# A change to a kernel

A Trainium2 kernel in raw Bass. Each change is traced through the code before it is run; then its result is given, and at the end why.

## The inputs

From the reference program:

~~~python
D_MODEL = 1024
BATCH = 1
SEQ = 256
DEPTH = 2
GRID_W = 64
HEAD_DIM = 64
NA_HEADS = (D_MODEL // 2) // HEAD_DIM
GQA_Q_HEADS = (D_MODEL // 2) // HEAD_DIM
GQA_KV_HEADS = GQA_Q_HEADS // 4
NA_KH_MAX = 8
NA_KW = 16
ROPE_THETA = 10000.0
Q_BLOCK = 128
NA_WIDTH = NA_HEADS * HEAD_DIM
GQA_WIDTH = GQA_Q_HEADS * HEAD_DIM
KV_WIDTH = GQA_KV_HEADS * HEAD_DIM
MIX_WIDTH = NA_WIDTH + GQA_WIDTH
IN_SPLITS = [NA_WIDTH, NA_WIDTH, NA_WIDTH, GQA_WIDTH, KV_WIDTH, KV_WIDTH]
IN_WIDTH = sum(IN_SPLITS)
IN_SPLIT_POINTS = [int(p) for p in np.cumsum(IN_SPLITS)[:-1]]
MEM_LEN = 256
MEM_HEADS = 4
MEM_HEAD_DIM = 128
MEM_WIDTH = MEM_HEADS * MEM_HEAD_DIM
D_FF = ((8 * D_MODEL // 3 + 127) // 128) * 128
CONV_W = 3
EPS = 1e-6
NEG_INF = -1e30
SSD_HEADS = 16
SSD_HEAD_DIM = 64
SSD_WIDTH = SSD_HEADS * SSD_HEAD_DIM
SSD_GROUPS = 4
SSD_STATE = 128
CONV_K = 4
SSD_CHUNK = 128
CONV_DIM = SSD_WIDTH + 2 * SSD_GROUPS * SSD_STATE
ATT_HEADS = 16
ATT_HEAD_DIM = 64
BAND_BLOCK = 128
def setup_inputs(seed=0):
    out = dict(first_inputs(seed))
    for name, value in second_inputs(seed + 1).items():
        if name != "x":
            out[name + "_2"] = value
    return out
def setup_inputs(seed=0):
    import zlib
    import numpy as np
    out = dict(_drawn_inputs(seed))
    spreads = {}
    factors = {'norm_mix': 4.271,
     'gqa_q_norm': 8.0,
     'gqa_k_norm': 8.0,
     'norm_mem_q': 8.0,
     'norm_mem_kv': 7.56,
     'ffn1_norm_2': 4.058,
     'd_skip_2': 37.256,
     'ssd_norm_2': 12.816,
     'q_norm_2': 22.08,
     'k_norm_2': 77.141,
     'ffn2_norm_2': 5.913,
     'conv_b_2': 3.253,
     'dt_bias_2': 2.711,
     'a_log_2': 3.3}
    for name, (base, spread) in spreads.items():
        noise = np.random.default_rng([zlib.crc32(name.encode()), seed]).standard_normal(out[name].shape)
        drawn = base * np.exp(spread * noise) if base else spread * noise
        out[name] = __import__('jax').numpy.asarray(drawn.astype(out[name].dtype))
    for name, factor in factors.items():
        out[name] = (out[name] * factor).astype(out[name].dtype)
    return out
~~~

## The kernel

This version passes the check below. Parts that the changes do not touch are left out, as marked.

~~~python
from contextlib import ExitStack
import numpy as np
import concourse.bass as bass
from concourse import mybir
F32 = mybir.dt.float32
FR = mybir.dt.float32r
I32 = mybir.dt.int32
ALU = mybir.AluOpType
ACT = mybir.ActivationFunctionType
AX = mybir.AxisListType
DEPTH = 2
S = 256
# ... lines 13 to 37 left out
    def then_inc(self, sig, *keys):
        sig.n += sig.step
        for k in keys:
            sig.at[k] = sig.n
        if self.ins is not None:
            self.ins.then_inc(sig.sem, sig.step)
class Queue:
# ... lines 45 to 56 left out
    def mm(self, o, l, r, first, last, share=False):
        return Issued(self.eng and self.eng.matmul(o, l, r, start=first, stop=last, skip_group_check=share))
    def turn(self, o, i, ident):
        return Issued(self.eng and self.eng.transpose(o, i, ident))
    def act(self, f, o, i, scale=1.0, bias=0.0, acc=None):
        if self.eng is None:
            return Issued(None)
        if f is ACT.Copy:
            return Issued(self.eng.activation(o, i, f, scale=scale))
        if acc is None:
            return Issued(self.eng.activation(o, i, f, bias=bias, scale=scale))
        return Issued(self.eng.activation(o, i, f, bias=bias, scale=scale, accum_out=acc))
# ... lines 69 to 99 left out
def build(nc, x, mem, wts, wdt, bias, par, cst, gf, out):
    with ExitStack() as ctx:
# ... lines 102 to 111 left out
        TMP = sb("TMP", [128, 5144])
# ... lines 113 to 137 left out
        hi, ahi, squared, aout, exped, ready = (
            signal(n) for n in ("hi", "ahi", "squared", "aout", "exped", "ready"))
# ... lines 140 to 149 left out
        WHOLE = tuple(range(7))
        WT, SCB, TRB, OB, STB = (0, 1, 2), (3, 4), (5,), (6,), (7,)
# ... lines 152 to 158 left out
        def bank(key):
            return PS[BANK[key]]
# ... lines 161 to 169 left out
            if side and m >= 14:
                return HH[:, m - 14, :], HL[:, m - 14, :]
            return GH[:, m, :], GL[:, m, :]
        def G2(side, m):
            if side and m >= 14:
                a, b = HH[:, m - 14:m - 12, :], HL[:, m - 14:m - 12, :]
            else:
                a, b = GH[:, m:m + 2, :], GL[:, m:m + 2, :]
            return a.rearrange("p k s -> p (k s)"), b.rearrange("p k s -> p (k s)")
        def src_t(i):
            return TMP[:, i % 2 * 512:i % 2 * 512 + 512]
        def exp_t(a, i):
            if a[0] == "dil":
                return TMP[:, 1024 + i % 4 * 384:1408 + i % 4 * 384]
# ... lines 184 to 191 stand in the diff
            return TMP[:, 4608 + t * 128:4736 + t * 128]
        def rot_tmp(t):
            return TMP[:, 4864 + t * 128:4992 + t * 128]
        def rot_sq(t):
            return SQ.rearrange("p k s -> p (k s)")[:, t * 512:t * 512 + 512]
        def band_t(i):
            return TMP[:, 3584 + i % 6 * 256:3840 + i % 6 * 256]
        def sq_t(i):
            return TMP[:, i % 4 * 256:i % 4 * 256 + 256]
        def dec_t(h):
            return TMP[:, 1024 + h % 4 * 512:1536 + h % 4 * 512]
        def yn_t(m):
            return band_t(m)
        def conv_t(i):
            return TMP[:, i % 8 * 520:i % 8 * 520 + 520]
# ... lines 207 to 209 left out
        def sq_wide(t):
            return TMP[:, t * 512:t * 512 + 512]
        def y_sq(m):
            return sq_t(m)
        def junk(i):
            return TMP[:, 3072 + i % 2 * 512:3584 + i % 2 * 512]
        def gate_t(t):
            return TMP[:, t * 512:t * 512 + 512]
        def pair_t(n):
            o = (1024, 1536, 2048, 2560, 4096, 4608)[n // 2 % 6] + n % 2 * 256
            return TMP[:, o:o + 256]
        def xs_t(k):
            return M[:, 6144 + k * 256:6400 + k * 256]
        def xs_pair(q):
            return M[:, 6144 + q * 512:6656 + q * 512]
# ... lines 225 to 231 stand in the diff
        def place(j):
            return j if j < 4 else j + 8 if j < 8 else j - 4
        SSD_RATE = 1.5
        def turn_at(n):
            return 0 if n <= 2 else 1 if n <= 4 else 2
        TAPPED = [7, 7, 8, 8, 9, 10, 10, 11, 12, 12, 13, 13, 14, 15, 16, 17, 18, 19] + [d + 1 for d in range(18, 2 * FF)]
        def taps_at(n):
            return [d for d in range(2 * FF) if TAPPED[d] == n]
        def pair_at(n, u, lag):
            return [p for p in range(FF) if TAPPED[2 * p + u] == n - lag]
        LAG = 8
        def pair_in(n, lag):
            return [(n - lag) // 2] if (n - lag) % 2 == 0 and 0 <= (n - lag) // 2 < FF else []
        GF = M[:, 0:1024]
        MEMT = TMP[:, 0:2048].rearrange("p (t d) -> p t d", t=2)
# ... lines 247 to 250 left out
        SCL = SM[:, 580:644].rearrange("p (t n) -> p t n", t=2)
# ... lines 252 to 258 left out
        DT, EA, ADT = smc(852, 32), smc(884, 16), smc(900, 32)
# ... lines 260 to 279 left out
        def na_heads(L):
            hs = []
            for h in range(8):
                p0, m = 64 * (h % 2), h // 2
                hs.append(dict(q=[NQ[p0:p0 + 64, m, t * 128:t * 128 + 128] for t in range(2)],
                               k=[NK[p0:p0 + 64, m, :]] * 2, scale=[SCN[:, t:t + 1] for t in range(2)],
                               bias=BIAS[:, h, :], v=[V1[:, t, h * 64:h * 64 + 64] for t in range(2)], dst=m,
                               q_by=(aout, ("nq", L, m)), k_by=(dout, ("nk", L, m)), v_by=("v", L),
                               scale_by=("scn", L)))
            return hs
        def gqa_heads(L):
            hs = []
            for h in range(8):
                g, m = h % 2, h // 2
                p0 = 64 * g
                hs.append(dict(q=[GQ[p0:p0 + 64, m, t * 128:t * 128 + 128] for t in range(2)],
# ... lines 296 to 298 left out
                               q_by=(aout, ("gqt", L, m // 2)), k_by=(aout, ("gkt", L)), v_by=("gkv", L),
                               scale_by=("scq", L)))
            return hs
        def mem_heads(L):
            hs = []
            for h in range(4):
                hs.append(dict(q=[MQ[:, h, t * 128:t * 128 + 128] for t in range(2)], k=[MK[:, h, :]] * 2,
                               scale=[SCM[:, t:t + 1] for t in range(2)], bias=None,
                               v=[MV[:, t, h * 128:h * 128 + 128] for t in range(2)], dst=h,
                               q_by=(aout, ("mq", L, h)), k_by=(aout, ("mk", L, h)), v_by=("mv", L),
                               scale_by=("scm", L)))
            return hs
        def dil_heads(L):
            hs = []
            for h in range(16):
                p0, m = 64 * (h % 2), h // 2
                hs.append(dict(q=[Q2[p0:p0 + 64, m, t * 128:t * 128 + 128] for t in range(2)],
# ... lines 316 to 319 left out
                               q_by=(aout, ("qkt", L, 0 if m < 4 else 3, m % 4 // 2)),
                               k_by=(aout, ("qkt", L, 1 + m // 4, m % 4 // 2)), v_by=("v2", L, h // 8),
# ... lines 322 to 326 left out
        def pe_program(e):
            holds, order, at = {}, list(range(8)), [0]
            def take(key, allowed):
                b = next(x for x in order if x in allowed)
                order.remove(b)
                order.append(b)
                old = holds.get(b)
                for by in (aout, dout, alo, xnew, made, joined):
                    if old in by.at:
                        e.wait_ge(by, old)
                holds[b], BANK[key] = key, b
                return PS[b]
            def low_of(key):
                return glo if key[0] == "g" else alo
            def turn_x(st, c, by, allowed=WHOLE):
                for k in (4 * c, 4 * c + 2):
                    ps = take(("xt", st, k // 2), allowed)
                    for i in range(4):
                        t, f = i % 2, k + i // 2
                        e.wait_ge(*by(c, t))
                        src = X[:, t, f * 128:f * 128 + 128]
                        m = e.turn(ps[:, i * 128:i * 128 + 128], src, ident)
                    m.then_inc(turned, ("xt", st, k // 2))
            def tm_wide(key, acts, ncol, allowed=WHOLE):
                ps = [take((key, t), allowed)[:, 0:ncol] for t in range(2)]
                for i, (ah, al, made_by) in enumerate(acts):
# ... lines 353 to 357 left out
                    at[0] += ncol // 128
                    for t in range(2):
                        e.mm(ps[t], t_cols(ah, t), wh, i == 0, False)
                        e.mm(ps[t], t_cols(ah, t), wl, False, False)
                        m = e.mm(ps[t], t_cols(al, t), wh, False, last)
                        done = [(key, t)] if last else []
                        if t == 1 and at[0] % 8 == 0:
                            done.append(("half", h))
                        if done:
                            m.then_inc(tile, *done)
                    HALF[key] = HALF[key, i] = h
                    yield
            def fm_four(keys, acts, st, by, allowed=WHOLE, over=None):
                ps = [take(k, allowed)[:, 0:S] for k in keys]
                HALF[keys[0], 0] = at[0] // 8
# ... lines 373 to 379 stand in the diff
                            ah, al, made_by = acts[i]
                            h, o = at[0] // 8, at[0] % 8 * 128
                            e.wait_ge(lo, "first" if at[0] < 4 else h)
                            e.wait_ge(low_of(made_by), made_by)
                            wh, wl = WH[:, h % HS, o:o + 128], WL[:, h % HS, o:o + 128]
                            e.mm(ps[n], wh, ah, i == 0, False)
                            e.mm(ps[n], wh, al, False, False)
                            m = e.mm(ps[n], wl, ah, False, i == 7)
                            at[0] += 1
                            done = [keys[n]] if i == 7 else []
                            if at[0] % 8 == 0:
                                done.append(("half", h))
                            if done:
                                m.then_inc(tile, *done)
                        HALF[keys[n]] = h
            def fm_tile(key, acts, allowed=WHOLE):
                ps = take(key, allowed)[:, 0:S]
                for i, (ah, al, made_by) in enumerate(acts):
# ... lines 398 to 402 left out
                    e.mm(ps, wh, ah, i == 0, False)
                    e.mm(ps, wh, al, False, False)
                    m = e.mm(ps, wl, ah, False, last)
# ... lines 406 to 412 left out
            def step_halves(ps, both, ah, made_by, first, last):
# ... lines 414 to 416 left out
                e.mm(ps[:, :], WH[:, h % HS, o:o + 128], both, first, False)
                m = e.mm(ps[:, 0:S], WL[:, h % HS, o:o + 128], ah, False, last)
                at[0] += 1
                return h, m
            def fm_halves(key, acts, xs, allowed=WHOLE):
                ps = take(key, allowed)
# ... lines 423 to 431 left out
            def fm_four_halves(keys, acts, xs, st, by):
                ps = [take(k, WHOLE + STB) for k in keys]
                HALF[keys[0], 0] = at[0] // 8
                for part in range(2):
                    for n in range(4):
                        if part == 0 and n == 2:
                            turn_x(st, 1, by, WHOLE + STB)
# ... lines 439 to 449 left out
            def put_over(key, cols, allowed=WHOLE):
                ps = take(key, allowed)
# ... lines 452 to 454 left out
            def rms_over(st, allowed=WHOLE):
                e.wait_ge(small, ("rx", st))
                put_over(("rb", st), [RX[:, t:t + 1].to_broadcast([128, 128]) for t in range(2)], allowed)
            def residual(name, acts, st=None, allowed=WHOLE, late=None, first=None):
                for c in range(2):
                    for i, _ in enumerate(tm_wide((name, c), acts, 512, allowed if c or first is None else first)):
                        if c == 1 and st is not None and i == turn_at(len(acts)):
                            turn_x(st, 0, lambda c, t: (xnew, (name, c, t)), allowed)
# ... lines 463 to 466 left out
                for _ in gen:
                    pass
            def attention(a, heads, widths, fill, rates, two=True, prep=None):
                n, rate = len(heads) // 2, iter(rates)
                def scores(i):
                    ps = []
                    for j in (2 * i, 2 * i + 1):
                        ps.append(take((a, "s", j), SCB[j % 2:j % 2 + 1]))
                        e.wait_ge(*heads[j]["q_by"])
                        e.wait_ge(*heads[j]["k_by"])
                    for t in range(2):
                        for u in range(2):
                            h = heads[2 * i + u]
                            m = e.mm(ps[u][:, keys_of(widths, t)], h["q"][t], h["k"][t], True, True)
# ... lines 481 to 487 stand in the diff
                    else:
                        blocks = [(0, 0), (128, 128), (256, 256)]
                    for d, s in blocks:
                        m = e.turn(ps[:, d:d + 128], exp_t(a, j)[:, s:s + 128], ident)
                    m.then_inc(turned, (a, j))
                def weigh(i):
                    if two:
# ... lines 495 to 512 stand in the diff
                        scores(i)
                    if i == 0:
                        yield
                    for u in range(2):
                        if i >= 1:
                            turn_probs(2 * i - 2 + u)
# ... lines 519 to 526 stand in the diff
                    e.mm(PS[7][:, 0:256], SQ[:, 0, 0:128], SQ[:, 0, :], True, True)
            def block1(L):
                side = 1 if L else 0
                mix = acts_of(("mix", L), side)
                mkv = acts_of(("mkv", L), 1 - side)
                if L == 0:
                    e.wait_ge(made, "zeros")
                    occupy(4)
                    e.wait_ge(id_in, 0)
                    turn_x(("mix", 0), 0, lambda c, t: (x_in[c], 0))
                    occupy(6)
                    fm_four([("nq", 0, m) for m in range(4)], mix, ("mix", 0), lambda c, t: (x_in[c], 0))
                    e.wait_ge(cst_in, 0)
                else:
                    fm_four([("nq", L, m) for m in range(4)], mix, ("mix", L), lambda c, t: (xnew, (("down", 0), c, t)))
# ... lines 542 to 544 left out
                if L == 0:
                    for k in range(0, KD, 2):
                        ps = take(("memt", k // 2), WHOLE)
                        for i in range(4):
                            t, f = i % 2, k + i // 2
                            e.wait_ge(made, ("mem", t))
                            m = e.turn(ps[:, i * 128:i * 128 + 128], MEMT[:, t, f * 128:f * 128 + 128], ident)
                        m.then_inc(turned, ("memt", k // 2))
                def turn_queries(q):
                    ps = take(("gqt", L, q), WT + STB)
# ... lines 555 to 559 left out
                def turn_keys():
                    ps = take(("gkt", L), WT)
# ... lines 562 to 565 left out
                def others():
                    yield from tm_wide(("v", L), mix, 512, WT + STB)
                    for m in range(2, 4):
                        fm_tile(("nk", L, m), mix, WT + STB)
                        yield
                    for i, _ in enumerate(tm_wide(("gkv", L), mix, 256, WT + STB)):
                        if i % 4 == 3:
                            yield
                    for i, _ in enumerate(tm_wide(("gq", L), mix, 512, WT + STB)):
                        if i % 2 == 1:
                            yield
                    fm_tile(("mk", L, 0), mkv, WT + STB)
                    yield
                    fm_tile(("mk", L, 1), mkv, WT + STB)
# ... lines 580 to 583 left out
                fm_tile(("mk", L, 2), mkv, WT + STB)
                fm_tile(("mk", L, 3), mkv, WT + STB)
# ... lines 586 to 588 left out
                def onward():
                    acts = [(GH[:, m, :], GL[:, m, :], (("na", L), m)) for m in range(4)]
                    yield from residual(("wo1", L), acts, allowed=WT + STB)
                    acts = [(GH[:, m, :], GL[:, m, :], (("gqa", L), m)) for m in range(4, 8)]
                    yield from residual(("wo2", L), acts, ("mq", L), WHOLE + STB, first=WT + STB)
# ... lines 594 to 598 left out
                fm_four([("mq", L, m) for m in range(4)], mq, ("mq", L), lambda c, t: (xnew, (("wo2", L), c, t)),
                        WHOLE + STB)
                def values():
                    yield from tm_wide(("mv", L), mkv, 512, WT)
                    acts = [(GH[:, m, :], GL[:, m, :], (("mem", L), m)) for m in range(2)]
                    yield from residual(("mo1", L), acts, allowed=WT)
                fill = Steps(values())
                run(attention(("mem", L), mem_heads(L), [256, 256], fill, MEM_RATES, two=False))
                fill.rest()
                acts = [(GH[:, m, :], GL[:, m, :], (("mem", L), m)) for m in range(2, 4)]
                run(residual(("mo2", L), acts, ("ffn", L), WHOLE + STB))
                ffn, whole = acts_of(("ffn", L), 0), acts_of(("wffn", L), 1)
                fm_four([("up", L, n) for n in range(4)], ffn, ("ffn", L), lambda c, t: (xnew, (("mo2", L), c, t)),
                        WHOLE + STB, WHOLE + STB)
                for n in range(4, 2 * FF):
                    fm_tile(("up", L, n), ffn if n < 7 else whole, WHOLE + STB)
                acts = [(*G(1, m), ("g", L, m)) for m in range(FF)]
                run(residual(("down", L), acts, ("mix", 1) if L == 0 else ("f1", 0)))
            def swiglu(f, L, side, by, st=None):
                acts, xs = acts_of((f, L), side), halves_of(side)
                fm_four_halves([(f, L, "t", n) for n in range(4)], acts, xs, (f, L), by)
                spread_at = 5 if f == "f1" and L == 0 else 4
                for n in range(4, 2 * FF):
                    if n == spread_at:
                        rms_over((f, L), WHOLE + STB)
                    fm_halves((f, L, "t", n), acts, xs, WHOLE + STB)
                acts = [(*G(side, m), (f, L, "g", m)) for m in range(FF)]
                run(residual((f, L, "down"), acts, st))
            def block2(L):
# ... lines 628 to 633 left out
                def turn_qk(b, q, allowed):
                    ps = take(("qkt", L, b, q), allowed)
                    if b in (1, 2):
                        e.wait_ge(scaled, ("k2", L, b, q))
                    else:
                        e.wait_ge(aout, ("qk", L, b))
# ... lines 640 to 643 left out
                def dt_raw():
                    ps = take(("dt", L), (6, 7))
                    e.wait_ge(made, ("wdl", L))
                    for k, (ah, al, _) in enumerate(mix):
                        wh, wl = WDH[:, k * 16:k * 16 + 16], WDL[:, k * 16:k * 16 + 16]
                        o = ps[0:16, 0:S]
                        e.mm(o, wh, ah, k == 0, False)
                        e.mm(o, wh, al, False, False)
                        m = e.mm(o, wl, ah, False, k == KD - 1)
                    m.then_inc(ssd, ("dt", L))
                def dt_turn():
                    ps = take(("dtt", L), (6, 7))
                    e.wait_ge(aout, ("dt", L))
# ... lines 657 to 660 left out
                def dt_sums():
                    ps = take(("cum", L), (0, 1))
                    e.wait_ge(small, ("adt", L))
                    for t in range(2):
                        e.mm(ps[:, t * 16:t * 16 + 16], cc(C_CA, 128), ADT[:, t * 16:t * 16 + 16], True, True)
                    e.mm(ps[:, 32:48], cc(C_CA + 127, 1).to_broadcast([128, 128]), ADT[:, 0:16], True,
                         True).then_inc(ssd, ("cum", L))
                    ps = take(("cumt", L), (0, 1))
                    for t in range(2):
                        for o in (0, 32):
                            m = e.mm(ps[o:o + 16, t * 128:t * 128 + 128], ADT[:, t * 16:t * 16 + 16], cc(C_CA, 128), True,
                                     True)
                    m.then_inc(ssd, ("cumt", L))
                for i, _ in enumerate(tm_wide(("qk", L, 0), mix, 512, (0, 1, 2, 3, 4, 5))):
                    if i == 1:
                        turn_x(("mix2", L), 1, lambda c, t: (xnew, (("f1", L, "down"), c, t)), WHOLE + STB)
# ... lines 677 to 696 left out
                def others():
# ... lines 698 to 701 left out
                    acts = [(GH[:, m, :], GL[:, m, :], (("dil", L), m)) for m in range(8)]
                    yield from residual(("wa", L), acts, allowed=WT + STB)
                def prepared():
                    for b in range(4):
                        ps = take(("xd", L, b), (0, 1) if b < 3 else STB)
# ... lines 707 to 713 left out
                    for g in range(4):
                        ps = take(("cb", L, g), STB)
                        e.wait_ge(ready, ("xc", L, 12 + g))
                        e.mm(ps[:, 0:256], XC[:, 8 + g, 0:128], XC[:, 12 + g, :], True, True)
                        e.mm(ps[:, 256:384], XC[:, 8 + g, 128:256], XC[:, 12 + g, 128:256], True, True).then_inc(
# ... lines 719 to 721 left out
                dilated = attention(("dil", L), dil_heads(L), [128, 256], fill, DIL_RATES, prep=Steps(prepared()))
# ... lines 723 to 730 left out
                def decay(h):
                    ps = take(("dec", L, h), (4, 5))
                    e.wait_ge(made, "head")
                    e.wait_ge(dout, ("cumt", L))
                    e.mm(ps[:, 0:256], HEAD[:, h:h + 1].to_broadcast([128, 128]), CUM, True, True).then_inc(
                        ssd, ("dec", L, h))
                def y_sums(g):
                    if g % 2 == 0:
                        take(("ys", L, g // 2), (3, 6))
                    ps = bank(("ys", L, g // 2))
                    for q in range(2):
                        m_ = 2 * g + q
                        e.wait_ge(squared, ("y", L, m_))
                        for t in range(2):
                            m = e.mm(ps[:, t * 2 + g % 2:t * 2 + g % 2 + 1],
# ... lines 746 to 752 left out
                def y_pair(p):
                    ob = take(("y", L, p), (3, 6))
                    e.wait_ge(dout, ("xd", L, 3))
                    os = [ob[64 * u:64 * u + 64, 0:256] for u in range(2)]
                    for u in range(2):
                        h = 2 * p + u
                        e.wait_ge(made, ("mask", L, h))
                        e.mm(os[u], XD[:, 0, h * 64:h * 64 + 64], dec_t(h)[:, 0:256], True, False)
                    for u in range(2):
                        h = 2 * p + u
                        m = e.mm(os[u][:, 128:256], XD[:, 1, h * 64:h * 64 + 64], dec_t(h)[:, 256:384], False, True)
# ... lines 764 to 794 left out
        def act_program(e):
# ... lines 796 to 798 left out
            def highs_to(n):
                while e.half <= n:
# ... lines 801 to 804 left out
                    e.act(ACT.Copy, WH[:, h % HS, :], RAW[:, h % RAWS, :]).then_inc(hi, h)
                    e.half += 1
            def high_x(st, k, gain, side):
                e.wait_ge(turned, ("xt", st, k // 2))
                e.act(ACT.Copy, H(side, k), bank(("xt", st, k // 2))[:, k % 2 * 256:k % 2 * 256 + 256],
                      scale=gain).then_inc(ahi, (st, k))
            def squares(st, c, by, gained=False):
# ... lines 812 to 815 left out
                for t in range(2):
                    e.wait_ge(*by(c, t))
# ... lines 818 to 844 left out
            def copies_x(st):
                for q in range(4):
                    e.wait_ge(alo, (st, 2 * q + 1))
                    e.act(ACT.Copy, xs_pair(q), bank(("xt", st, q))[:, :]).then_inc(aout, ("xt", st, q))
            def high_whole(st, k, gain, side):
                e.wait_ge(wider if st[0] == "wffn" else widened, (st, k // 2))
                e.act(ACT.Copy, H(side, k), xs_t(k), scale=gain).then_inc(ahi, (st, k))
# ... lines 852 to 858 left out
            def out(dst, key, scale=1.0):
                highs(key)
                e.wait_ge(tile, key)
                e.act(ACT.Copy, dst, bank(key)[:, 0:S], scale=scale).then_inc(aout, key)
            def values_out(key, dst, c0, rx_by):
                e.wait_ge(small, rx_by)
                for t in range(2):
                    e.wait_ge(tile, (key, t))
                    i = e.act(ACT.Copy, dst[:, t, c0:c0 + 512], bank((key, t))[:, :], scale=RX[:, t:t + 1])
                    if t == 0:
                        i.then_inc(aout, (key, 0))
                    else:
                        i.then_inc(aout, (key, 1), key)
            def attention(a, heads, widths, fill, rates, two=True, prep=None):
                n, rate = len(heads) // 2, iter(rates)
                tot = 512 if widths[0] == 256 else 384
                def exps(j):
                    h = heads[j]
                    biased = h["bias"] is not None
                    nm, den = smc(520 + 4 * (j % 4), 2), smc(522 + 4 * (j % 4), 2)
                    if j >= 4:
                        e.wait_ge(turned, (a, j - 4))
                    e.wait_ge(small, (a, "max", j))
                    src = src_t(j) if biased else bank((a, "s", j))
                    for t in range(2):
                        sl = keys_of(widths, t)
                        m = e.act(ACT.Exp, exp_t(a, j)[:, sl], src[:, sl], scale=1.0 if biased else h["scale"][t],
                                  bias=nm[:, t:t + 1], acc=den[:, t:t + 1])
                        if t == 0:
                            m.then_inc(exped, (a, j, 0))
                    if biased:
                        m.then_inc(exped, (a, j))
# ... lines 891 to 900 stand in the diff
                        d = heads[2 * i]["dst"]
                        e.act(ACT.Copy, GH[:, d, :], bank((a, "o", i))[:, 0:256]).then_inc(ahi, (a, d))
                        return
                    for j in (2 * i, 2 * i + 1):
                        d = heads[j]["dst"]
# ... lines 906 to 914 stand in the diff
                        probs(2 * i - 1)
                    if i < n:
                        exps(2 * i)
                    if i >= 1 and short and not both:
                        probs(2 * i - 1)
                    if i < n:
                        exps(2 * i + 1)
                    if i == 0:
                        yield
                    fill.beat(next(rate))
                    if i >= 1 and not short and not both:
                        probs(2 * i - 1)
                    fill.beat(next(rate))
                    fill.beat(next(rate))
# ... lines 929 to 935 stand in the diff
                if L == 0:
                    for k in range(4):
                        high_x(("mix", 0), k, col(P_MIX + k), 0)
                        if k == 1:
                            e.wait_ge(first_in, 0)
                            e.act(ACT.Copy, WH[:, 0, 0:512], RAW[:, 0, 0:512]).then_inc(hi, "first")
                    e.wait_ge(raw[0], 0)
                    e.act(ACT.Copy, WH[:, 0, 512:1024], RAW[:, 0, 512:1024]).then_inc(hi, 0)
                    e.half = 1
                    highs_to(1)
                    for c in range(2):
                        squares(("mix", 0), c, lambda c, t: (x_in[c], 0))
                    highs_to(2)
                    for k in range(4, 8):
                        high_x(("mix", 0), k, col(P_MIX + k), 0)
                    highs_to(4)
                    e.wait_ge(mem_in, 0)
                    for t in range(2):
                        for c in range(2):
                            e.wait_ge(squared)
                            e.act(ACT.Square, junk(c), MEMT[:, t, c * 512:c * 512 + 512],
                                  acc=SS[:, 8 + 2 * t + c:9 + 2 * t + c]).then_inc(squared, ("mem", c, t))
# ... lines 958 to 963 left out
                if L == 0:
                    for k in range(0, KD, 2):
                        e.wait_ge(turned, ("memt", k // 2))
                        e.act(ACT.Copy, MEMX[:, k:k + 2, :].rearrange("p k s -> p (k s)"),
                              bank(("memt", k // 2))[:, :]).then_inc(aout, ("memt", k // 2))
                e.wait_ge(par_in, 0)
                def keys_out():
                    for t in range(2):
# ... lines 972 to 974 left out
                        i = e.act(ACT.Copy, V1[:, t, 512:640], bank(key)[:, 128:256], scale=RX[:, t:t + 1])
                        if t == 0:
                            i.then_inc(aout, key)
                        else:
                            i.then_inc(aout, key, ("gkv", L))
# ... lines 980 to 984 left out
                def memory_key(m):
                    key = ("mk", L, m)
                    e.wait_ge(tile, key)
                    e.act(ACT.Copy, MK[:, m, :], bank(key)[:, 0:S]).then_inc(aout, key)
                def rotated_queries(q):
                    key = ("gqt", L, q)
                    e.wait_ge(turned, key)
                    e.act(ACT.Copy, GQ[:, 2 * q:2 * q + 2, :].rearrange("p m s -> p (m s)"),
                          bank(key)[:, :]).then_inc(aout, key)
                def rotated_keys():
                    key = ("gkt", L)
                    e.wait_ge(turned, key)
                    e.act(ACT.Copy, GK, bank(key)[:, 0:S]).then_inc(aout, key)
                def memory(k):
                    e.act(ACT.Copy, H(1 - side, k), MEMX[:, k, :], scale=col(pb + P_MKV + k)).then_inc(
                        ahi, (("mkv", L), k))
                def others():
# ... lines 1002 to 1009 left out
                    e.wait_ge(aout)
# ... lines 1011 to 1055 left out
                def values():
# ... lines 1057 to 1061 left out
                    for t in range(2):
                        e.wait_ge(tile, (("mv", L), t))
                        i = e.act(ACT.Copy, MV[:, t, :], bank((("mv", L), t))[:, :])
                        if t == 0:
                            i.then_inc(aout, (("mv", L), 0))
                        else:
                            i.then_inc(aout, (("mv", L), 1), ("mv", L))
# ... lines 1069 to 1072 left out
                run(attention(("mem", L), mem_heads(L), [256, 256], fill, MEM_RATES, two=False))
                fill.rest()
                run(residual(("mo2", L), 2, ("ffn", L), lambda k: col(pb + P_FFN + k), 0))
                rest_of_x(("ffn", L), lambda k: col(pb + P_FFN + k), 0, ("up", L, 0))
# ... lines 1077 to 1094 left out
                def high(p):
                    e.wait_ge(made, ("gv", L, p))
                    e.act(ACT.Copy, G(1, p)[0], conv_c(2 * p + 1)).then_inc(ahi, ("g", L, p))
                highs(("up", L, 0))
                copies_x(("ffn", L))
                for n in range(2 * FF + 5):
# ... lines 1101 to 1105 left out
                    for p in pair_at(n, 1, 2):
                        high(p)
# ... lines 1108 to 1117 left out
            def swiglu(f, L, side, gain, then=(), final=False):
                def rest(n):
# ... lines 1120 to 1123 left out
                    e.act(ACT.Copy, pair_t(n), bank(key)[:, S:2 * S]).then_inc(aout, key)
# ... lines 1125 to 1127 left out
                def high(p):
                    e.wait_ge(made, (f, L, "h", p))
                    e.act(ACT.Copy, G(side, p)[0], pair_t(2 * p + 1)).then_inc(ahi, (f, L, "g", p))
# ... lines 1131 to 1135 left out
                for n in range(2 * FF + LAG):
# ... lines 1137 to 1140 left out
                    for p in pair_in(n, 6):
                        high(p)
# ... lines 1143 to 1147 left out
            def block2(L):
# ... lines 1149 to 1157 left out
                e.act(ACT.Copy, WDH[:, :], WD[:, :]).then_inc(ready, ("wdh", L))
                def raw_out(b):
                    for t in range(2):
# ... lines 1161 to 1165 left out
                        i = e.act(ACT.Copy, raw_t(b, t), bank(key)[:, :])
                        if t == 0:
                            i.then_inc(aout, key)
                        else:
                            i.then_inc(aout, key, ("qk", L, b))
                def features(b, q):
# ... lines 1172 to 1175 left out
                    e.act(ACT.Copy, dst, bank(key)[:, :], scale=col(pb + (Q_KN if b in (1, 2) else Q_QN))).then_inc(
                        aout, key)
# ... lines 1178 to 1201 left out
                for n in range(16):
# ... lines 1203 to 1207 left out
                    if n == 2:
                        e.wait_ge(ssd, ("dt", L))
                        e.act(ACT.Copy, SQ[0:16, 3, :], bank(("dt", L))[0:16, 0:S]).then_inc(aout, ("dt", L))
# ... lines 1211 to 1216 left out
                    if n == 10:
                        e.wait_ge(ssd, ("cumt", L))
                        for o in (0, 32):
                            i = e.act(ACT.Copy, CUM[o:o + 16, :], bank(("cumt", L))[o:o + 16, 0:256])
# ... lines 1221 to 1243 left out
                dilated = attention(("dil", L), dil_heads(L), [128, 256], fill, DIL_PARTS)
# ... lines 1245 to 1256 left out
                def decay(h):
                    e.wait_ge(made, ("seg", L, h))
                    tb, ab = dec_t(h), bank(("dec", L, h))
                    e.act(ACT.Exp, tb[:, 128:256], ab[:, 128:256], bias=L0[:, h:h + 1]).then_inc(aout, ("dec", L, h))
# ... lines 1261 to 1267 left out
                def yk_high(m):
                    e.wait_ge(made, ("yn", L, m))
                    e.act(ACT.Copy, GH[:, 8 + m, :], yn_t(m)).then_inc(ahi, ("yk", L, m))
# ... lines 1271 to 1300 left out
            e.act(ACT.Copy, SS[:, 13:14], SS[:, 12:13])
# ... lines 1302 to 1306 left out
        def dve_program(e):
# ... lines 1308 to 1327 left out
            def widen(st, by, q):
                e.wait_ge(aout, ("xt", st, q))
                x = xs_pair(q).rearrange("p (k s) -> p k s", k=2)
                e.tt(x, x, RB[:, :].unsqueeze(1).to_broadcast([128, 2, S]), ALU.mult).then_inc(wider, (by, q))
# ... lines 1332 to 1363 left out
            def first_norms():
                e.wait_ge(squared, ("mem", 1, 1))
# ... lines 1366 to 1434 left out
            def attention(a, heads, widths, fill, rates, two=True, prep=None):
                n, tot, rate = len(heads) // 2, sum(widths), iter(rates)
                def low(i):
                    for j in ((2 * i + 1,) if two else (2 * i, 2 * i + 1)):
                        d, o = heads[j]["dst"], (a, "o", i if two else j)
                        e.wait_ge(ahi, (a, d))
                        e.tt(GL[:, d, :], bank(o)[:, 0:256], GH[:, d, :].bitcast(F32), ALU.subtract).then_inc(
                            alo, (a, d), o)
                def maxima(j):
                    h = heads[j]
# ... lines 1445 to 1461 left out
                    if widths[0] == widths[1]:
                        e.peak(nm, src[:, 0:tot].rearrange("p (t k) -> p t k", t=2)).then_inc(small, (a, "max", j))
# ... lines 1464 to 1469 left out
                            e.tt(nm[:, t:t + 1], nm[:, t:t + 1], h["scale"][t], ALU.mult).then_inc(
                                small, (a, "max", j))
                def inverse(j):
                    den = smc(522 + 4 * (j % 4), 2)
                    if heads[j]["bias"] is not None:
                        e.wait_ge(exped, (a, j))
                    else:
                        e.wait_ge(aout, (a, "e", j))
                    e.recip(den, den).then_inc(small, (a, "den", j))
                for i in range(n + 1):
                    if i < n:
                        maxima(2 * i)
                        maxima(2 * i + 1)
                    if i == 0:
# ... lines 1484 to 1490 stand in the diff
                    for u in range(3):
# ... lines 1492 to 1497 stand in the diff
                pb = L * P1
                def gain(k):
                    return col(pb + P_MIX + k)
                if L == 0:
                    for k in range(4):
                        low_x(("mix", 0), k, gain(k), 0)
                        if k in (1, 3):
                            o = k // 2 * 512
                            e.wait_ge(hi, 0 if o else "first")
                            e.tt(WL[:, 0, o:o + 512], RAW[:, 0, o:o + 512], WH[:, 0, o:o + 512].bitcast(F32),
                                 ALU.subtract).then_inc(lo, 0 if o else "first")
                            e.half = 1
                    lows_to(2)
                    for k in range(4, 8):
# ... lines 1512 to 1514 left out
                    for t in range(2):
                        lows_to(5 + t)
                        e.ts(MEMT[:, t, :], MEMT[:, t, :], RM[:, t:t + 1], None, ALU.mult).then_inc(made, ("mem", t))
# ... lines 1518 to 1536 left out
                def rotate(out, tmp, src, cos, sin, heads, key):
                    def by_half(a, h):
                        return a.rearrange("p (h a r f) -> p h a r f", a=2, r=2, f=16)[:, :, :, h, :]
                    e.tt(out.rearrange("p (h d) -> p h d", h=heads), src.rearrange("p (h d) -> p h d", h=heads),
                         cos.unsqueeze(1).to_broadcast([128, heads, 64]), ALU.mult).then_inc(made)
                    e.wait_ge(added)
                    for h in range(2):
                        by = sin.rearrange("p (a r f) -> p a r f", a=2, r=2)[:, :, h, :]
                        m = e.tt(by_half(tmp, h), by_half(src, 1 - h),
                                 by.unsqueeze(1).to_broadcast([128, heads, 2, 16]), ALU.mult)
# ... lines 1547 to 1642 left out
                run(attention(("mem", L), mem_heads(L), [256, 256], fill, MEM_RATES, two=False))
# ... lines 1644 to 1646 left out
                run(residual(("mo2", L), 2, ("ffn", L), gain_f, 0))
                lows_to(HALF[("up", L, 0), 0] + AHEAD)
                for k in range(4, 8):
                    low_x(("ffn", L), k, gain_f(k), 0)
                norm(("ffn", L))
                lows_to(HALF["up", L, 0] + AHEAD - 1)
                rms_over(("ffn", L))
                e.wait_ge(dout)
                widen(("ffn", L), ("wffn", L), 0)
                widen(("ffn", L), ("wffn", L), 1)
# ... lines 1657 to 1683 left out
                for n in range(2 * FF + 5):
# ... lines 1685 to 1689 left out
                    if n == 1:
                        widen(("ffn", L), ("wffn", L), 2)
                        widen(("ffn", L), ("wffn", L), 3)
# ... lines 1693 to 1707 left out
            def swiglu(f, L, side, gain, then=(), final=False):
                def join(n):
                    key, u = (f, L, "t", n), pair_t(n)
                    e.wait_ge(aout, key)
# ... lines 1712 to 1716 left out
                def low(p):
                    gh, gl = G(side, p)
                    e.wait_ge(ahi, (f, L, "g", p))
                    e.tt(gl, pair_t(2 * p + 1), gh.bitcast(F32), ALU.subtract).then_inc(alo, (f, L, "g", p))
# ... lines 1721 to 1728 left out
                for n in range(2 * FF + LAG):
# ... lines 1730 to 1742 left out
                    for p in pair_in(n, 7):
                        low(p)
# ... lines 1745 to 1747 left out
            def block2(L):
# ... lines 1749 to 1856 left out
                def z_end(m):
                    key = ("z", L, m)
                    e.wait_ge(scored, (("dil", L), 2 * m + 1))
# ... lines 1860 to 1874 left out
                def prepared():
                    for b in range(4):
# ... lines 1877 to 1879 left out
                        for t in range(2):
                            dst = XD[:, t, b * 256:b * 256 + 256].rearrange("p (h d) -> p h d", h=4)
                            by = DT[:, t * 16 + 4 * b:t * 16 + 4 * b + 4].unsqueeze(2).to_broadcast([128, 4, 64])
                            m = e.tt(dst, ps[:, t * 256:t * 256 + 256].rearrange("p (h d) -> p h d", h=4), by, ALU.mult)
# ... lines 1884 to 1891 left out
                dilated = attention(("dil", L), dil_heads(L), [128, 256], fill, DIL_PARTS, prep=Steps(prepared()))
# ... lines 1893 to 2012 left out
        def pool_program(e):
# ... lines 2014 to 2024 left out
            def widen(st, by):
                e.wait_ge(dout, ("rb", st))
                for q in range(4):
                    e.wait_ge(aout, ("xt", st, q))
                    x = xs_pair(q).rearrange("p (k s) -> p k s", k=2)
                    e.tt(x, x, RB[:, :].unsqueeze(1).to_broadcast([128, 2, S]), ALU.mult).then_inc(widened, (by, q))
# ... lines 2031 to 2038 left out
            for L in range(DEPTH):
# ... lines 2040 to 2046 left out
                divide(("mem", L), 4, [256, 256])
                e.wait_ge(weighed, (("mem", L), 1))
# ... lines 2049 to 2051 left out
                e.wait_ge(squared, (("ffn", L), 1, 1))
# ... lines 2053 to 2068 left out
            for L in range(DEPTH):
# ... lines 2070 to 2072 left out
                for b in (1, 2):
                    e.wait_ge(aout, ("qk", L, b))
                    for q in range(2):
                        for t in range(2):
                            k = raw_t(b, t)[:, q * 256:q * 256 + 256].rearrange("p (h d) -> p h d", h=4)
                            o = 8 * b + 4 * q
                            by = SCL[:, t, o:o + 4].unsqueeze(2).to_broadcast([128, 4, 64])
                            m = e.tt(k, k, by, ALU.mult)
                        m.then_inc(scaled, ("k2", L, b, q))
                divide(("dil", L), 16, [128, 256])
# ... lines 2083 to 2088 left out
        def sp_program(e):
# ... lines 2090 to 2103 left out
            e.dma(MEMT, mem).then_inc(mem_in, 0)
            half(4)
            for h in range(RAWS, 2 * UNITS):
# ... lines 2107 to 2110 left out
                if h == HALVES1 - 20:
                    e.wait_ge(weighed, (("mem", 0), 1))
                    e.dma(BIAS, bias[1, :, :, :]).then_inc(bias_in, 1)
                if h == 2 * HALVES1 - 20:
                    e.wait_ge(weighed, (("mem", 1), 1))
# ... lines 2116 to 2219 left out
def constants():
# ... lines 2221 to 2235 left out
    for dil in (4, 16):
        cnt += (dist >= 0) & (dist % dil == 0) & (dist // dil <= 128)
# ... lines 2238 to 2249 left out
def prepare(d):
# ... lines 2251 to 2259 left out
    return {"x": tm(d["x"]), "mem": tm(d["mem"]), "wts": weights(d), "wdt": np.ascontiguousarray(wdt),
# ... lines 2261 to 2274 left out
~~~

## The check

Each version is built for the chip and then run in the instruction-level simulator with its race detector on. The run must end, and the outputs must be finite and agree with the reference within bounds. A version can fail by a data race, a semaphore race, a deadlock, NaN or inf, wrong values, a read of memory that it has not written, or a refusal by the build. The simulator fills memory that was never written with NaN and refuses most reads of bytes that still belong to an earlier tile.

## Change 1, to the kernel above

~~~diff
--- before.py
+++ after.py
@@ -184,8 +184,10 @@
             if i % 4 == 3:
                 return M[:, 11776:12288]
             return TMP[:, 1024 + i % 4 * 512:1536 + i % 4 * 512]
-        def prob_t(i):
-            return TMP[:, 2560 + i % 2 * 512:3072 + i % 2 * 512]
+        def prob_t(a, i):
+            if a[0] != "mem":
+                i = i % 2
+            return TMP[:, 2560 + i * 512:3072 + i * 512]
         def rot_q(t):
             return TMP[:, 3584 + t * 512:4096 + t * 512]
         def rot_k(t):
@@ -225,7 +227,7 @@
         NA_RATES = [3, 3, 3] + [1, 1, 0] * 3 + [1, 1, 1]
         NA_PARTS = [3, 3, 3] + [1, 1, 1] + [1, 2, 1] * 2 + [1, 1, 1]
         GQA_RATES = [1, 1, 0] * 5
-        MEM_RATES = [2, 2, 2, 1, 1, 0, 1, 1, 2]
+        MEM_RATES = [1, 1, 1, 2, 3, 0, 0, 0, 0]
         DIL_RATES = [1, 1, 1] + [1, 1, 0] * 3 + [0, 1, 0] * 5
         PREP_RATES = [0, 0, 0] + [0, 1, 0] + [1, 1, 0] + [0, 0, 0] + [1, 0, 0] * 5
         DIL_PARTS = [0, 0, 0] + [2, 2, 1] + [1, 1, 0] * 2 + [0, 1, 0] * 5
@@ -373,7 +375,7 @@
                 for part in range(2):
                     for n in range(4):
                         if part == 0 and n == (3 if st and st[0] in ("mq", "ffn") else 2) and st is not None:
-                            turn_x(st, 1, by)
+                            turn_x(st, 1, by, allowed if st[0] == "ffn" else WHOLE)
                         if part == 1 and n == 3 and over is not None:
                             rms_over(st, over)
                         for i in range(4 * part, 4 * part + 4):
@@ -481,7 +483,7 @@
                             if t == 1:
                                 m.then_inc(scored, (a, 2 * i + u))
                 def turn_probs(j):
-                    ps = take((a, "t", j), TRB)
+                    ps = take((a, "t", j), SCB[0:1] if a[0] == "mem" and j == 3 else TRB)
                     e.wait_ge(scaled, (a, "p", j))
                     if widths[0] == 256:
                         blocks = [(0, 0), (128, 256), (256, 128), (384, 384)]
@@ -495,18 +497,18 @@
                         ob = take((a, "o", i), OB)
                         os = [ob[64 * u:64 * u + 64, 0:256] for u in range(2)]
                     else:
-                        os = [take((a, "o", 2 * i + u), OB + STB)[:, 0:256] for u in range(2)]
+                        os = [take((a, "o", 2 * i + u), (6 + u,) if i == 0 else (4 + u,))[:, 0:256] for u in range(2)]
                     for j in (2 * i, 2 * i + 1):
                         e.wait_ge(aout, heads[j]["v_by"])
                         e.wait_ge(aout, (a, "t", j))
                     for u in range(2):
-                        e.mm(os[u], heads[2 * i + u]["v"][0], prob_t(u)[:, 0:256], True, False)
+                        e.mm(os[u], heads[2 * i + u]["v"][0], prob_t(a, 2 * i + u)[:, 0:256], True, False)
                     for u in range(2):
                         v = heads[2 * i + u]["v"][1]
                         if widths[0] == 256:
-                            m = e.mm(os[u], v, prob_t(u)[:, 256:512], False, True)
+                            m = e.mm(os[u], v, prob_t(a, 2 * i + u)[:, 256:512], False, True)
                         else:
-                            m = e.mm(os[u][:, 128:256], v, prob_t(u)[:, 256:384], False, True)
+                            m = e.mm(os[u][:, 128:256], v, prob_t(a, 2 * i + u)[:, 256:384], False, True)
                     m.then_inc(weighed, (a, i))
                 for i in range(n + 1):
                     if i < n:
@@ -519,8 +521,11 @@
                         fill.beat(next(rate))
                         if prep is not None:
                             prep.beat(PREP_RATES[3 * i + u])
-                    if i >= 1:
+                    if i >= 1 and two:
                         weigh(i - 1)
+                    if i == n and not two:
+                        for k in range(n):
+                            weigh(k)
                     fill.beat(next(rate))
             def occupy(n):
                 for _ in range(n):
@@ -891,10 +896,10 @@
                     else:
                         m.then_inc(aout, (a, "s", j), (a, "e", j))
                 def probs(j):
-                    if j >= 2:
+                    if j >= 2 and two:
                         e.wait_ge(weighed, (a, j // 2 - 1))
                     e.wait_ge(turned, (a, j))
-                    e.act(ACT.Copy, prob_t(j)[:, 0:tot], bank((a, "t", j))[:, 0:tot]).then_inc(aout, (a, "t", j))
+                    e.act(ACT.Copy, prob_t(a, j)[:, 0:tot], bank((a, "t", j))[:, 0:tot]).then_inc(aout, (a, "t", j))
                 def high(i):
                     e.wait_ge(weighed, (a, i))
                     if two:
@@ -906,9 +911,7 @@
                         e.act(ACT.Copy, GH[:, d, :], bank((a, "o", j))[:, 0:256]).then_inc(ahi, (a, d))
                 short = a[0] == "gqa"
                 for i in range(n + 1):
-                    if i >= 2 and not two:
-                        high(i - 2)
-                    both = a[0] == "dil" and i >= 2
+                    both = a[0] == "dil" and i >= 2 or not two and i == n
                     if i >= 1:
                         probs(2 * i - 2)
                     if both:
@@ -929,7 +932,8 @@
                     if i >= 1 and two:
                         high(i - 1)
                 if not two:
-                    high(n - 1)
+                    for i in range(n):
+                        high(i)
             def block1(L):
                 side = 1 if L else 0
                 pb = L * P1
@@ -1484,7 +1488,7 @@
                         yield
                     if i < n:
                         inverse(2 * i)
-                    if i >= 2:
+                    if i >= 2 and two:
                         low(i - 2)
                     if i < n:
                         inverse(2 * i + 1)
@@ -1492,6 +1496,8 @@
                         fill.beat(next(rate))
                         if prep is not None:
                             prep.beat(PREP_RATES[3 * i + u])
+                if not two:
+                    low(n - 2)
                 low(n - 1)
             def block1(L):
                 side = 1 if L else 0
~~~

### Trace

1. Hunks in order.
- `prob_t(a, i)`: for "mem" four slots in TMP, at 2560, 3072, 3584 and 4096, 512 columns each; other attentions keep two.
- `MEM_RATES`: nine beats, now 1,1,1,2,3,0,0,0,0; read by PE, ACT and DVE.
- `fm_four`: the second `turn_x` may use bank 7 for "ffn".
- `turn_probs`: mem j=3 goes to bank 3.
- `weigh`: outputs go to banks 6, 7 for pair 0 and 4, 5 for pair 1; the `prob_t` index is the head.
- PE loop: mem weighs both pairs at i=2.
- ACT `probs`: the `weighed` wait is dropped for mem. `high` moves to the end, and i=n issues probs(2) and probs(3) together.
- DVE: low(0) and low(1) both come after the loop.

2. Space and shape. The last mem slot is 4096:4608, inside TMP's 5144 columns. The mem `exp_t` slots are 1024:2560 plus M 11776:12288, so they do not meet 2560:4608. All operands remain float tiles in SBUF or full PSUM banks, so no operand changes kind.

3. Earlier users of the new columns 3584:4608. `rot_q` covers them exactly. PE reads it in `turn_queries`, and ACT has waited `turned` in `rotated_queries` for both q before it reaches mem. `junk(1)` is 3584:4096 and is the output of ACT squares. Could ACT's prob_t(2) write be unordered with ACT's own earlier square? mem scores are scaled by `("scm", L)`, a DVE statistic built from those squares. probs(2) waits `turned`, behind `scaled`, the denominator and the maximum, all downstream of DVE's mq norm. The norm body is not printed, but prob_t(1) already overlaid junk(0) in the same way.

4. Is the dropped `weighed` wait needed? It guarded reuse of two slots. With four slots for four heads, probs(2) writes 3584 and probs(3) writes 4096, both untouched by weigh(0). Closed by `prob_t`. The next layer's mem comes after `high(i)`, which waits `weighed` for each i.

5. Later users. ACT's ffn squares and conv tiles may overwrite these columns. ACT's final loop waits `weighed` 0 and 1. Pool waits `(weighed, (("mem", L), 1))`, and weigh(1) is PE's last reader; the Trainium skill's TensorE page says matmuls complete in program order, so that value covers weigh(0) too.

6. PE bank walk. i=0: s0 in 3, s1 in 4; three mv steps in banks from 0, 1, 2. i=1: s2 in 3, s3 in 4 after `aout` for s0 and s1; t0 in 5, two steps, t1 in 5 after aout t0, three steps. i=2: t2 in 5 after aout t1; t3 in 3 after aout s2, issued by exps(2). weigh(0) takes 6 and 7; weigh(1) takes 4 (holder s3, released by exps(3)) and 5 (holder t2, released by probs(2)). DVE's maxima reads of s2 and s3 precede the ACT exps through `small`. The Trainium skill's PSUM page asks for guarding by bank; each reuse has a wait on its last reader. Each output starts with start=True in its own bank, so no group clears another.

7. Does weigh find V? Beats before it on PE: 1+1+1+2+3 = 8, and `tm_wide` yields once per act, so all eight mv acts are issued and `tile` (mv,0),(mv,1) is incremented. ACT must issue the MV copies before it blocks in high(0). ACT's generator is partly left out. The old rates gave 2+2+2+1+1+0 = 8 beats before the old high(0) at i=2, which waited a weigh(0) needing `("mv", L)`. Since that version ran, the copies fall within eight steps; the new rates also give eight by the end of i=1.

8. Can beats cross in i=1? ACT: probs(0), exps(2), exps(3), beat 2, probs(1), beats 3 and 0. Suppose the MV copy came already inside the beat of 2. It would wait for PE's mv end, and PE needs only turn_probs(1) in between. That needs aout t0 (already issued by probs(0)) and scaled p1 from Pool. No cycle. At i=2, probs(2) and probs(3) need turned 2 and 3; PE's turn 3 needs only aout s2 and scaled p3, not probs(2). No cycle.

9. DVE: maxima(2), maxima(3), inverse(2), inverse(3), eight beats in total, inverses at i=2 none, then low(0), low(1). Each waits `ahi` from ACT's final loop, which waits PE's weighs. PE's mo1 runs in `fill.rest()` and needs alo for heads 0 and 1, given by low(0). The old low(0) also came after eight DVE beats, so no mo1 result sits inside them. The `alo` key for each output bank is still incremented.

10. Bank order after mem. Oldest first: 3,6,7,4,5, then x,y,z of 0..2. mo2 c=0 takes 3,6; c=1 takes 7,4; xt(ffn,0..1) takes 5,x; the four ups take y,z,3,6. Second turn_x: 7,4, whose holders are mo2 c=1, released by `xnew`, which turn_x needs anyway. With WHOLE alone, 7 would be skipped and bank 5, holding xt(ffn,0), would be taken early; the hunk avoids that.

11. `rms_over` then takes bank 5, held by xt(ffn,0), released by `copies_x`. Does ACT reach it without the row sums? Printed: `rest_of_x`, `highs(("up", L, 0))`, `copies_x(("ffn", L))`, each needing `turned`, weight halves or `alo`. DVE issues low_x 4..7 before its `rms_over`. Up tile 0 ends at the 33rd to 36th product, and rms_over is issued after 44, so the halves that ACT may need freed are past. The bodies of `highs` and `rest_of_x` are left out; nothing printed closes a cycle.

12. GH slots 2 and 3 are now written before mo1. Readers of the older contents (wo1) precede weigh on PE, and mo1 reads only 0 and 1. SP's bias wait on weighed(mem,1) comes after no more weight consumption than before, since the old rates gave at least ten steps before weigh(1).

13. The altered bank rotation carries into later blocks with restricted sets. `take` waits on registered releases, so data stay guarded; a cycle there would depend on left-out lines, and none follows from printed ones.

14. Weighing: no fault is found. The riskiest new access is the unguarded ACT write of prob_t(2) and prob_t(3), closed by the four disjoint slots and by `high` waiting `weighed`. The remaining risk is a bank-order deadlock in or after the ffn. The forecast is a pass.

Verdict before the run: it passes the check (chance of passing: 82 in 100).

### Result

The version passed the check. It also gave the right result on a Trainium2 chip.

## Why change 1 passed

A near version deadlocked:

~~~text
DeadlockException: Deadlock detected!
simulate(): machine quiescent with 53 timeline(s) still parked — deadlock:
  core 0 I-11527: parked on SemWait { wait: SyncWait { sync_type: semaphore, id: 125, ant_name: Some("s_aout"), wait_mode: sem_ge_imm, wait_value: Some(58), wait_reg: None }, receive_overhead_ns: 29 }
  core 0 I-161: p
~~~

From that version to this one:

~~~diff
--- before.py
+++ after.py
@@ -376,5 +376,5 @@
                     for n in range(4):
                         if part == 0 and n == (3 if st and st[0] in ("mq", "ffn") else 2) and st is not None:
-                            turn_x(st, 1, by)
+                            turn_x(st, 1, by, allowed if st[0] == "ffn" else WHOLE)
                         if part == 1 and n == 3 and over is not None:
                             rms_over(st, over)
~~~

The place most easily broken is the bank rotation into the ffn. After mem and mo1 the order, oldest first, is 3, 6, 7, 4, 5, then banks 0 to 2. mo2 takes 3, 6, 7, 4. The first `turn_x` puts `("xt", ("ffn", L), 0)` in bank 5 and its second tile in one of 0 to 2. The four ups take the other two, then 3 and 6. The order is now 7, 4, 5 and so on.

With `turn_x(st, 1, by, allowed if st[0] == "ffn" else WHOLE)` the last two turned tiles take 7 and 4. Bank 5 goes later to `rms_over`.

In the near version `turn_x(st, 1, by)` uses `WHOLE`, which lacks 7. It takes 4, then 5, and `take` waits for `aout` of the tile in 5. That comes only from `copies_x(("ffn", L))`, which ACT issues after `rest_of_x`. The latter must wait `turned` of the tile PE has not issued (its body is left out, but `high_x` shows the wait). This is a cycle.

The message shows I-11527 parked on `s_aout` at 58; likely this is PE's wait, though the engine and key are not named. The deciding rule is the code's: `take` picks the oldest allowed bank and waits for its holder's release.

The trace in hindsight. Step 10 decided it: it replayed the rotation and named bank 5 under `WHOLE`; step 11 followed the release to `copies_x`.

Step 11 is false in "Up tile 0 ends at the 33rd to 36th product, and rms_over is issued after 44". `fm_four` has 4 tiles of 8 products, 32 in all. Tile 0 ends with products 17 to 20, and `rms_over` comes after 16 + 12 = 28. Its conclusion survives, since 20 is below 28.

Steps 3, 7 and 11 leaned on left-out bodies (norm, the ACT fill, `highs` and `rest_of_x`), and step 13 on unprinted later blocks. The result settles the deadlock doubts of 7, 11 and 13 in the simulator, and the chip run gave the right result.

To carry over. When a change alters which PSUM banks an attention uses last, replay the oldest-first rotation into the next block, and check that no tile takes a bank whose release its consumer engine issues only after waiting for that same tile.
